# A change to a kernel

A Trainium2 kernel in Tile. Each change is traced through the code before it is run; then its result is given, and at the end why.

## The inputs

From the reference program:

~~~python
D_MODEL = 1024
BATCH = 1
SEQ = 1024
DEPTH = 1
D_MIX = D_MODEL
D_A = D_MIX // 2
D_B = D_MIX - D_A
HEADS_A = 4
HEAD_DIM_A = D_A // HEADS_A
HEADS_B = 8
CHUNK = 128
CONV_B_WIDTH = 31
D_FF = 2816
CONV_F_WIDTH = 3
D_IN = 2 * D_A + 2 * D_B
LN_EPS = 1e-5
DEEPNORM_ALPHA = (2.0 * DEPTH) ** 0.25
DEEPNORM_BETA = (8.0 * DEPTH) ** -0.25
kernel_name = "hybrid_sgu_conformer_convffn_deepnorm"
_first_inputs = setup_inputs
_narrow_inputs = setup_inputs
~~~

The reference program's inputs, by name, type and shape:

~~~text
x: float32 [1, 1024, 1024]
w_in: float32 [1024, 2048]
b_in: float32 [2048]
ln_a_g: float32 [4, 128]
ln_a_b: float32 [4, 128]
w_spatial: float32 [4, 128, 128]
b_spatial: float32 [4, 128]
conv_b_w: float32 [31, 512]
conv_b_b: float32 [512]
ln_b_g: float32 [512]
ln_b_b: float32 [512]
w_out: float32 [1024, 1024]
b_out: float32 [1024]
ln1_g: float32 [1024]
ln1_b: float32 [1024]
w_up: float32 [1024, 5632]
conv_f_w: float32 [3, 5632]
conv_f_b: float32 [5632]
w_down: float32 [2816, 1024]
ln2_g: float32 [1024]
ln2_b: float32 [1024]
~~~

## The kernel

This version passes the check below. Parts that the changes do not touch are left out, as marked.

~~~python
import numpy as np
import concourse.bacc as bacc
import concourse.bass as bass
import concourse.tile as tile
from concourse import mybir
from concourse.bass_utils import run_bass_kernel_spmd
from concourse.masks import make_identity
F32 = mybir.dt.float32
F32R = mybir.dt.float32r
AF = mybir.ActivationFunctionType
ALU = mybir.AluOpType
PSUM = bass.MemoryType.PSUM
P = 128
D = 1024
S = 1024
KT = D // P
NF = 22
KW = 31
PAD = KW - 1
EPS = 1e-5
ALPHA = 2.0 ** 0.25
NP = NF // 2
NOFF = 6
PRIO = 400
UA = 4
MORE = 24
FILL = 17
C_BIN = 0
C_LAG = C_BIN + 16
C_LAB = C_LAG + 4
C_CBW = C_LAB + 4
C_CBB = C_CBW + 4 * KW
C_LBG = C_CBB + 4
C_LBB = C_LBG + 4
C_CFW = C_LBB + 4
C_CFB = C_CFW + 2 * NF * 3
C_END = C_CFB + 2 * NF
def build(tc, xT, x, w_in, w_out, w_up, w_down, cvec, wsT, rows, bsp, out):
    nc = tc.nc
    ts = lambda i, n: slice(i * n, (i + 1) * n)
    with tc.tile_pool(name="const", bufs=1) as cp, tc.tile_pool(name="w", bufs=1) as wp, tc.tile_pool(
        name="a", bufs=16
    ) as ap_, tc.tile_pool(name="b", bufs=16) as bp, tc.tile_pool(name="raw", bufs=6) as rawp, tc.tile_pool(
        name="xr", bufs=8
    ) as xp, tc.tile_pool(name="r", bufs=3) as rp, tc.tile_pool(
        name="st", bufs=3
    ) as stp, tc.tile_pool(name="mm", bufs=2, space=PSUM) as mmp, tc.tile_pool(
        name="d", bufs=1, space=bass.MemoryType.DRAM
    ) as dp:
        cv = cp.tile([P, C_END], F32, name="cv")
        ident = cp.tile([P, P], F32, name="ident")
        def col(i):
            return cv[:, i : i + 1]
        def A(dt, name, shape=(P, 1024)):
            return ap_.tile(list(shape), dt, tag="A", name=name)
        def load(src, name):
            t = rawp.tile([P, 1024], F32, tag="raw", name=name)
            nc.sync.dma_start(t, src)
            return t
        last_pool = [None]
        def split(raw, hi, lo, hi_eng, lo_eng):
            if hi_eng is nc.scalar:
                nc.scalar.copy(hi, raw)
            else:
                hi_eng.tensor_copy(hi, raw)
            lo_eng.tensor_tensor(out=lo, in0=raw, in1=hi.bitcast(F32), op=ALU.subtract)
            if lo_eng is nc.gpsimd:
                last_pool[0] = nc.cur_bb.bb.instructions[-1]
        def wsplit(raw, name, lo_eng=None):
            hi = wp.tile([P, 1024], F32R, tag="whi", name=f"{name}h", bufs=2)
            lo = wp.tile([P, 1024], F32R, tag="wlo", name=f"{name}l", bufs=2)
            split(raw, hi, lo, nc.scalar, lo_eng or nc.gpsimd)
            return hi, lo
        epst = cp.tile([P, 1], F32, name="epst")
        x1d, xb, braw = {}, {}, []
        def xop(name, pool=None):
            if pool is None:
                return [[A(F32R, f"{name}{q}{i}", (P, 2, 512)) for i in range(2)] for q in "hl"]
            return [
                [pool.tile([P, 2, 512], F32R, tag="B", name=f"{name}{q}{i}") for i in range(2)] for q in "hl"
            ]
        def rstd_row(mv, name, shift):
            ve = stp.tile([P, 4], F32, tag="row", name=f"row{name}", bufs=4)
            hv, sd, y, t = (ve[:, i : i + 1] for i in range(4))
            v = nc.vector
            nc.scalar.activation(sd, mv[:, 1:2], AF.Sqrt, bias=epst)
            v.tensor_scalar(out=hv, in0=mv[:, 1:2], scalar1=-0.5, scalar2=-0.5 * EPS, op0=ALU.mult, op1=ALU.add)
            v.reciprocal(y, sd)
            v.scalar_tensor_tensor(out=t, in0=y, scalar=hv, in1=y, op0=ALU.mult, op1=ALU.mult)
            v.scalar_tensor_tensor(out=y, in0=t, scalar=1.5, in1=y, op0=ALU.add, op1=ALU.mult)
            if not shift:
                return y, None
            v.scalar_tensor_tensor(out=sd, in0=mv[:, 0:1], scalar=-1.0, in1=y, op0=ALU.mult, op1=ALU.mult)
            return y, sd
        def rstd(var, mu, n, name):
            hv, y, t, nb = (
                stp.tile([P, n], F32, tag=f"{q}{n}", name=f"{q}{name}", bufs=2) for q in ("hv", "y", "t", "nb")
# ... lines 98 to 107 left out
        with tc.tile_pool(name="ps", bufs=2, space=PSUM) as psp:
            def misc(name, shape=(P, 512)):
                return psp.tile(list(shape), F32, tag="misc", name=name)
# ... lines 111 to 113 left out
            warm = rawp.tile([P, 1024], F32, tag="raw", name="warm")
            warmr = wp.tile([P, 1024], F32R, tag="whi", name="warmr", bufs=2)
            nc.vector.memset(warm[:, 0:512], 0.0)
            nc.vector.tensor_copy(warmr[:, 0:512], warm[:, 0:512])
            wps = psp.tile([P, 512], F32, tag="cacc", name="warmps")
            for _ in range(6):
                nc.tensor.matmul(wps, warmr[:, 0:P], warmr[:, 0:512], start=True, stop=True)
            def raw_w(i):
                w_raw[i] = rawp.tile([P, 1024], F32, tag="raw", name=f"wr{i}")
                w_hl[i] = (
                    wp.tile([P, 1024], F32R, tag="whi", name=f"w{i}h", bufs=2),
                    wp.tile([P, 1024], F32R, tag="wlo", name=f"w{i}l", bufs=2),
                )
            def part_w(i, a, b, eng):
                nc.sync.dma_start(w_raw[i][:, a:b], w_in[order[i]][:, a:b])
                split(w_raw[i][:, a:b], w_hl[i][0][:, a:b], w_hl[i][1][:, a:b], nc.scalar, eng)
            def part_x(k, a, b):
                if a == 0:
                    xraw[k] = A(F32, f"xraw{k}")
                    xhi[k] = bp.tile([P, 1024], F32R, tag="B", name=f"xhi{k}")
                    xlo[k] = bp.tile([P, 1024], F32R, tag="B", name=f"xlo{k}")
                nc.sync.dma_start(xraw[k][:, a:b], xT[k][:, a:b])
                split(xraw[k][:, a:b], xhi[k][:, a:b], xlo[k][:, a:b], nc.scalar, nc.vector)
# ... lines 137 to 152 left out
            for j in range(4):
                t = xp.tile([P, PAD + S], F32, tag="x", name=f"ybin{j}")
                nc.gpsimd.memset(t[:, 0:PAD], 0.0)
                ybin.append(t)
            wraw = rp.tile([P, 2, 4, P], F32, tag="R", name="wsraw")
            whl = rp.tile([P, 2, 4, P], F32R, tag="R", name="wshl")
            ones = cp.tile([P, P], F32, name="ones")
            onesr = cp.tile([P, P], F32R, name="onesr")
            def spatial_setup():
# ... lines 162 to 174 left out
                for h in range(4):
# ... lines 176 to 178 left out
                    )
            def mm_steps(ps, w, ks, rhs_hi, rhs_lo, halves=(0, 1)):
                hi, lo = w
                for k in ks:
                    for wt, xt, first in ((hi, rhs_hi, True), (hi, rhs_lo, False), (lo, rhs_hi, False)):
                        for hf in halves:
                            nc.tensor.matmul(
                                ps[hf] if isinstance(ps, list) else ps[:, ts(hf, 512)], wt[:, ts(k, P)], xt(k, hf),
                                start=first and k == 0, stop=(not first) and wt is lo and k == KT - 1,
                            )
# ... lines 189 to 191 left out
            def conv_part(j, hf):
                xin, off = ybin[j], hf * 512
                n = next(i for i, p in enumerate(pairs) if (j, hf) in p)
                if n not in ptile:
                    ptile[n] = [
                        xp.tile([P, 1054], F32, tag="x", name=f"part{n}_{i}")[:, 0:1024].rearrange(
# ... lines 198 to 214 left out
            def conv(j, hf):
                xin, off = ybin[j], hf * 512
                acc = psp.tile([P, 512], F32, tag="cacc", name=f"acc{j}_{hf}")
# ... lines 218 to 252 left out
            def fill(n):
                for _ in range(min(n, left[0])):
                    if not next(queue, False):
                        break
                    left[0] -= 1
            yb_hl = {}
            def ln_b(hf):
                assert all((j, hf) in done for j in range(4))
                xn = []
                for c in range(2):
                    if hf == 0:
                        xn.append(A(F32, f"xn{hf}_{c}", (P, 2, 512)))
                    else:
                        xn.append(wp.tile([P, 2, 512], F32, tag=("whi", "wlo")[c], name=f"xn{hf}_{c}", bufs=2))
                xn = [xn[c // 2][:, c % 2] for c in range(4)]
                st = stp.tile([P, 4, 6], F32, tag="bst", name=f"bst{hf}")
                mv = stp.tile([P, 4, 2], F32, tag="bmv", name=f"bmv{hf}")
# ... lines 270 to 294 left out
            def sgu_norm(hs):
                st = stp.tile([P, 16, 6], F32, tag="ast", name=f"ast{hs[0]}", bufs=1)
                mv = stp.tile([P, 16, 2], F32, tag="amv", name=f"amv{hs[0]}", bufs=1)
# ... lines 298 to 347 left out
            def glu(j, pg, pa):
                sg = A(F32, f"sg{j}")
                nc.scalar.activation(sg, pg, AF.Sigmoid, bias=col(C_BIN + 12 + j))
                for i, p in enumerate(pa if isinstance(pa, list) else [pa]):
                    n = 512 if isinstance(pa, list) else 1024
                    nc.vector.scalar_tensor_tensor(
                        out=ybin[j][:, PAD + i * n : PAD + (i + 1) * n], in0=p, scalar=col(C_BIN + 8 + j),
                        in1=sg[:, ts(i, n)], op0=ALU.add, op1=ALU.mult,
                    )
            def prefetch(i):
                if i < 16:
                    w_raw[i] = load(w_in[order[i]], f"wr{i}")
            def presplit(i):
                if i < 16:
                    w_hl[i] = wsplit(w_raw[i], f"w{i}")
            pss = {}
            pss[0] = mmp.tile([P, 1024], F32, tag="mm", name="ps0")
# ... lines 365 to 378 left out
            for i in range(2, 16):
# ... lines 380 to 382 left out
                ps = mmp.tile([P, 1024], F32, tag="mm", name=f"ps{i}")
# ... lines 384 to 406 left out
                else:
                    h = ct
                    with tc.high_priority(offset=PRIO):
                        if h < UA:
                            us[h] = A(F32, f"u{h}")
                        else:
                            us[h] = xp.tile([P, PAD + S], F32, tag="x", name=f"u{h}")[:, 0:1024]
# ... lines 414 to 430 left out
            def load_wo(k, lo_eng):
                raw = load(w_out[k], f"wor{k}")
                if k == korder[0]:
                    wo[k] = wsplit(raw, f"wo{k}", lo_eng)
                    return
                hi = bp.tile([P, 1024], F32R, tag="B", name=f"woh{k}")
                lo = bp.tile([P, 1024], F32R, tag="B", name=f"wol{k}")
                split(raw, hi, lo, nc.scalar, lo_eng)
                wo[k] = (hi, lo)
# ... lines 440 to 451 left out
            brow = rp.tile([P, 1024], F32, tag="R", name="brow")
# ... lines 453 to 455 left out
            def load_res(s):
                t = xp.tile([P, PAD + S], F32, tag="x", name=f"xres{s}")
                nc.sync.dma_start(t[:, 0:1024], x[s])
                with tc.issue_after(last_pool[0]):
                    nc.gpsimd.tensor_tensor(out=t[:, 0:1024], in0=t[:, 0:1024], in1=brow, op=ALU.add)
                xs_[s] = t[:, 0:1024]
            for s in range(4):
                load_res(s)
            g1 = rp.tile([P, 1024], F32, tag="R", name="g1row")
            b1 = rp.tile([P, 1024], F32, tag="R", name="b1row")
            nc.sync.dma_start(g1, rows[1:2].broadcast_to([P, 1024]))
            nc.sync.dma_start(b1, rows[2:3].broadcast_to([P, 1024]))
            def ytile(k, s):
                j, hf, so = k % 4, s // 4, s % 4
                if k < 4:
                    return [t[:, j % 2, ts(so, P)] for t in ya_hl[j // 2, hf]]
                return [t[j // 2][:, j % 2, ts(so, P)] for t in yb_hl[hf]]
            def out_steps(po, s, k, first, last):
                yh, yl = ytile(k, s)
                wh, wl = wo[k]
                for i, (a, b) in enumerate(((yh, wh), (yh, wl), (yl, wh))):
                    for hf in range(2):
                        nc.tensor.matmul(
                            po[:, ts(hf, 512)], a, b[:, ts(hf, 512)], start=first and i == 0, stop=last and i == 2
                        )
            def ln_rows(t, ps, name, shift=True):
                st = stp.tile([P, 2, 6], F32, tag="lst", name=f"lst{name}")
                mv = stp.tile([P, 2], F32, tag="lmv", name=f"lmv{name}")
                nc.vector.scalar_tensor_tensor(out=t, in0=t, scalar=ALPHA, in1=ps, op0=ALU.mult, op1=ALU.add)
                for i in range(2):
                    nc.vector.bn_stats(st[:, i], t[:, ts(i, 512)])
                nc.vector.bn_aggr(mv, st)
                return (*rstd_row(mv, name, shift), mv[:, 0:1])
# ... lines 489 to 501 left out
            def keep_x1(s):
                x1d[s] = dp.tile([P, D], F32, name=f"x1d{s}")
                nc.sync.dma_start(x1d[s], xs_[s])
            def x1_T(s):
                so = s % 4
                if so == 0:
                    xb[0, 0], xb[1, 0] = xop("b11"), xop("b21")
                    braw.extend(rawp.tile([P, 2, 512], F32, tag="raw", name=f"braw{i}") for i in range(2))
                t = xs_[s]
                for g in range(2):
                    tp = psp.tile([P, 4, P], F32, tag=("misc", "cacc")[g], name=f"x1t{s}_{g}")
# ... lines 513 to 522 left out
            for s in range(2):
                po[s] = mmp.tile([P, 1024], F32, tag="mm", name=f"po{s}")
            for n, k in enumerate(korder):
                for s in range(2):
                    out_steps(po[s], s, k, n == 0, n == KT - 1)
            with tc.high_priority(offset=PRIO):
                for _ in lnb1:
                    pass
            for s in range(2):
                ln1(s, po[s])
            for s in range(2, 8):
                if s >= 4:
                    load_res(s)
                po[s] = mmp.tile([P, 1024], F32, tag="mm", name=f"po{s}")
                for n, k in enumerate(korder):
                    out_steps(po[s], s, k, n == 0, n == KT - 1)
                    if s >= 4 and n == 3:
                        x1_T(s - 4)
                ln1(s, po[s])
            up0 = []
            for i in range(2):
                up0.append(wsplit(load(w_up[i * NF], f"ur{i}"), f"u{i}"))
        hd = {}
        ups, uw = {}, {}
        def unit_ps(f, pool, tag):
            ups[f] = [pool.tile([P, 1024], F32, tag=tag, name=f"up{q}{f}", bufs=2) for q in "gv"]
        def prod(out, w, x, first, last):
            for k in range(4):
                for i, (a, b) in enumerate(((0, 0), (0, 1), (1, 0))):
                    nc.tensor.matmul(
                        out, w[a][:, ts(k, P)], x[b][k // 2][:, k % 2],
                        start=first and k == 0 and i == 0, stop=last and k == 3 and i == 2,
                        skip_group_check=True,
                    )
        def conv3(ct, ps, c, halves=((0, 1024),)):
            w = lambda k: col(C_CFW + 3 * ct + k)
            for a, b in halves:
                nc.scalar.activation(c[:, a:b], ps[:, a:b], AF.Identity, bias=col(C_CFB + ct), scale=w(2))
                for k, sh in ((1, 1), (0, 2)):
                    o = max(a, sh)
                    nc.vector.scalar_tensor_tensor(
                        out=c[:, o:b], in0=ps[:, o - sh : b - sh], scalar=w(k), in1=c[:, o:b], op0=ALU.mult,
                        op1=ALU.add,
                    )
        def gate_tile(f, halves=((0, 1024),)):
            cg = rp.tile([P, 1024], F32, tag="R", name=f"cg{f}")
            conv3(f, ups[f][0], cg, halves)
            nc.scalar.activation(cg, cg, AF.Silu)
            return cg
        def value_tile(f, cg, halves=((0, 1024),)):
            cval = rp.tile([P, 1024], F32, tag="R", name=f"cv{f}")
            conv3(NF + f, ups[f][1], cval, halves)
            nc.vector.tensor_tensor(out=cg, in0=cg, in1=cval, op=ALU.mult)
            hd[f] = dp.tile([P, S], F32, name=f"hd{f}")
            nc.sync.dma_start(hd[f], cg)
        raws = {}
        def xt(name):
            return xp.tile([P, PAD + S], F32, tag="x", name=name)[:, 0:1024]
        def load_unit(f):
            if f < NF:
                raws[f] = []
                for i in range(2):
                    t = xt(f"ur{f}_{i}")
                    nc.sync.dma_start(t, w_up[f + i * NF])
                    raws[f].append(t)
        def op_tile(name, n):
            if n % 2:
                t = wp.tile([P, 1024], F32R, tag=("whi", "wlo")[n // 2 % 2], name=name, bufs=2)
            else:
                t = A(F32R, name)
            return t[:, 0:512], t[:, 512:1024]
        nop = [0]
        def split_op(raw, name):
            hi, lo = op_tile(name, nop[0])
            nop[0] += 1
            split(raw, hi, lo, nc.scalar, nc.gpsimd)
            return hi, lo
        def prep_unit(f):
            if f >= NF:
                return
            (g, v), tt = raws[f], nc.vector.tensor_tensor
            a11, a12, a21, a22 = g[:, 0:512], g[:, 512:1024], v[:, 0:512], v[:, 512:1024]
            sa, sb = xt(f"sa{f}"), xt(f"sb{f}")
            s1, s2, s3, s4 = sa[:, 0:512], sa[:, 512:1024], sb[:, 0:512], sb[:, 512:1024]
            w = uw[f] = {}
            w[1] = split_op(a11, f"wa{f}")
            w[2] = split_op(a12, f"wb{f}")
            tt(out=s1, in0=a21, in1=a22, op=ALU.add)
            tt(out=s2, in0=s1, in1=a11, op=ALU.subtract)
            w[6] = split_op(s2, f"ws2{f}")
            w[5] = split_op(s1, f"ws1{f}")
            tt(out=s3, in0=a11, in1=a21, op=ALU.subtract)
            w[7] = split_op(s3, f"ws3{f}")
            tt(out=s4, in0=a12, in1=s2, op=ALU.subtract)
            w[3] = split_op(s4, f"ws4{f}")
            w[4] = split_op(a22, f"wd{f}")
        def unit(f):
            z, y = ups[f][0][:, 0:512], ups[f][0][:, 512:1024]
            x, w22 = ups[f][1][:, 0:512], ups[f][1][:, 512:1024]
            w = uw[f]
            sa = rawp.tile([P, 1024], F32, tag="raw", name=f"pa{f}")
            sb = rawp.tile([P, 1024], F32, tag="raw", name=f"pb{f}")
            p1, u2, p5 = sa[:, 0:512], sa[:, 512:1024], sb[:, 0:512]
            v = nc.vector.tensor_tensor
            prod(x, w[1], xb[0, 0], True, False)
            prod(z, w[2], xb[1, 0], True, True)
            nc.scalar.copy(p1, x)
            prod(x, w[6], xt_[2], False, False)
            v(out=z, in0=z, in1=p1, op=ALU.add)
            prod(y, w[5], xt_[1], True, False)
            nc.scalar.copy(u2, x)
            prod(x, w[7], xt_[3], False, False)
            nc.scalar.copy(p5, y)
            prod(y, w[3], xb[1, 1], False, True)
            v(out=w22, in0=x, in1=p5, op=ALU.add)
            v(out=y, in0=y, in1=u2, op=ALU.add)
            prod(x, w[4], xt_[4], False, True)
        xt_ = {}
        with tc.tile_pool(name="tx", bufs=2, space=PSUM) as txp:
# ... lines 642 to 644 left out
            def x1_T2(s):
# ... lines 646 to 648 left out
                for g in range(2):
                    tp = txp.tile([P, 4, P], F32, tag=f"tx{g}", name=f"x1u{s}_{g}")
                    for c in range(4):
                        nc.tensor.transpose(tp[:, c], t[:, ts(g * 4 + c, P)], ident)
                    for i in range(2):
                        split(
                            tp[:, 2 * i : 2 * i + 2], xb[g, 1][0][i][:, :, sl], xb[g, 1][1][i][:, :, sl],
                            nc.scalar, nc.vector,
                        )
                    tps.append(tp)
                return tps
            def x1_sums(s, tps):
                sl = ts(s % 4, P)
                ta, tb = (xt(f"tq{s}_{i}").rearrange("p (a c d) -> p a c d", a=2, c=4) for i in range(2))
                t1, t2, t3, t4 = ta[:, 0], ta[:, 1], tb[:, 0], tb[:, 1]
                tt = nc.vector.tensor_tensor
                for i in range(2):
                    q = slice(2 * i, 2 * i + 2)
                    raw = braw[i][:, :, sl]
                    tt(out=t1[:, q], in0=tps[0][:, q], in1=raw, op=ALU.subtract)
                    tt(out=t2[:, q], in0=tps[1][:, q], in1=t1[:, q], op=ALU.subtract)
                    tt(out=t3[:, q], in0=t2[:, q], in1=raw, op=ALU.subtract)
                    tt(out=t4[:, q], in0=xb[1, 0][0][i][:, :, sl].bitcast(F32), in1=t2[:, q], op=ALU.subtract)
                    tt(out=t4[:, q], in0=t4[:, q], in1=xb[1, 0][1][i][:, :, sl].bitcast(F32), op=ALU.add)
                for n, t in ((2, t2), (1, t1), (3, t3), (4, t4)):
                    for i in range(2):
                        split(
                            t[:, 2 * i : 2 * i + 2], xt_[n][0][i][:, :, sl], xt_[n][1][i][:, :, sl],
                            nc.scalar, nc.gpsimd,
                        )
            unit_ps(0, mmp, "mm")
            def first_steps(q, hf, ks):
                for k in ks:
                    for n, (a, b) in enumerate(((0, 0), (0, 1), (1, 0))):
                        nc.tensor.matmul(
                            ups[0][q][:, ts(hf, 512)], up0[q][a][:, ts(k, P)], xb[k // 4, hf][b][k % 4 // 2][:, k % 2],
                            start=k == 0 and n == 0, stop=k == KT - 1 and n == 2,
                        )
            load_unit(1)
            tps = {}
            for q in range(2):
                for k in range(KT):
                    first_steps(q, 0, [k])
                    if q == 0 and k in (0, 2, 4):
                        tps[4 + k // 2] = x1_T2(4 + k // 2)
                        x1_sums(4 + k // 2, tps[4 + k // 2])
                    if q == 1 and k == 5:
                        tps[7] = x1_T2(7)
                        x1_sums(7, tps[7])
            for q in range(2):
                first_steps(q, 1, range(KT))
            prep_unit(1)
            hv = ((0, 512), (512, 1024))
            value_tile(0, gate_tile(0, hv), hv)
        wops, hops, xr_, wsum = {}, {}, {}, {}
        blocks = [
            ((2, 3), (0,)), ((0, 1), (0, 1)), ((2, 3), (1, 2)), ((0, 1), (2, 3)), ((2, 3), (3, 4)), ((0, 1), (4, 5)),
            ((2, 3), (5, 6)), ((0, 1), (6, 7)), ((2, 3), (7, 8)), ((0, 1), (8,)),
        ] + [((p,), (9, 10)) for p in (0, 1, 2, 3)]
        def sum_prep(kp):
            w0, w1 = (load(w_down[2 * kp + i], f"dq{i}_{kp}") for i in range(2))
            tt = nc.vector.tensor_tensor
            b11, b12, b21, b22 = w0[:, 0:512], w0[:, 512:1024], w1[:, 0:512], w1[:, 512:1024]
            tt(out=b11, in0=b12, in1=b11, op=ALU.subtract)
            tt(out=b12, in0=b22, in1=b12, op=ALU.subtract)
            tt(out=b22, in0=b22, in1=b11, op=ALU.subtract)
            tt(out=b21, in0=b21, in1=b22, op=ALU.subtract)
            wsum[kp] = []
            for i, w in enumerate((w0, w1)):
                hi = rawp.tile([P, 1024], F32R, tag="raw", name=f"dsh{i}_{kp}")
                lo = w.bitcast(F32R)
                split(w, hi, lo, nc.scalar, nc.gpsimd)
                for q, t in (("h", hi), ("l", lo)):
                    d = dp.tile([P, 1024], F32, name=f"ds{q}{i}_{kp}")
                    nc.sync.dma_start(d, t.bitcast(F32))
                    wsum[kp].append(d)
        def wop_prep(kp):
            ops = []
            for i, d in enumerate(wsum[kp]):
                t = A(F32R, f"ds{kp}_{i}")
                nc.sync.dma_start(t.bitcast(F32), d)
                ops.append((t[:, 0:512], t[:, 512:1024]))
            b0 = rawp.tile([P, 512], F32, tag="raw", name=f"db0_{kp}")
            nc.sync.dma_start(b0, w_down[2 * kp][:, 0:512])
            b1 = load(w_down[2 * kp + 1], f"db1_{kp}")
            h0 = A(F32R, f"dh0_{kp}", (P, 2, 512))
            split(b0, h0[:, 0], h0[:, 1], nc.scalar, nc.gpsimd)
            if kp % 3 == 2:
                h1, l1 = (bp.tile([P, 1024], F32R, tag="B", name=f"d{q}1_{kp}") for q in "hl")
            else:
                h1, l1 = (wp.tile([P, 1024], F32R, tag=f"w{q}", name=f"d{q[0]}1_{kp}", bufs=2) for q in ("hi", "lo"))
            split(b1, h1, l1, nc.scalar, nc.gpsimd)
            (t1h, t3h), (t1l, t3l), (t4h, t2h), (t4l, t2l) = ops
            wops[kp] = {
                1: (h0[:, 0], h0[:, 1]), 2: (h1[:, 0:512], l1[:, 0:512]), 3: (h1[:, 512:1024], l1[:, 512:1024]),
                5: (t1h, t1l), 6: (t2h, t2l), 7: (t3h, t3l), 4: (t4h, t4l),
            }
        hset = {}
        def hop_prep(n):
            pairs_, ks = blocks[n]
            c0 = pairs_[0] // 2 * 256
            nk = len(ks)
            raw = []
            for i in range(2):
                t = rawp.tile([P, 2, nk, 256], F32, tag="raw", name=f"hr{n}_{i}")
                for j, kp in enumerate(ks):
                    nc.sync.dma_start(
                        t[:, :, j], hd[2 * kp + i].rearrange("p (m c) -> p m c", m=2)[:, :, c0 : c0 + 256]
                    )
                raw.append(t)
            a11, a21, a12, a22 = raw[0][:, 0], raw[0][:, 1], raw[1][:, 0], raw[1][:, 1]
            ss = [rawp.tile([P, 2, nk, 256], F32, tag="raw", name=f"hs{n}_{i}") for i in range(2)]
            s1, s2, s4 = ss[0][:, 0], ss[0][:, 1], ss[1][:, 0]
            tt = nc.vector.tensor_tensor
            tt(out=s1, in0=a21, in1=a22, op=ALU.add)
            tt(out=a21, in0=a11, in1=a21, op=ALU.subtract)
            tt(out=s2, in0=s1, in1=a11, op=ALU.subtract)
            tt(out=s4, in0=a12, in1=s2, op=ALU.subtract)
            op = lambda q: bp.tile([P, 2, nk, 256], F32R, tag="B", name=f"ho{n}_{q}")
            o = [op(i) for i in range(7)]
            split(raw[0], o[0], o[1], nc.scalar, nc.gpsimd)
            split(raw[1], o[2], o[3], nc.scalar, nc.gpsimd)
            split(ss[0], o[4], o[5], nc.scalar, nc.gpsimd)
            split(s4, o[6][:, 0], o[6][:, 1], nc.scalar, nc.gpsimd)
            return {
                1: (o[0][:, 0], o[1][:, 0]), 7: (o[0][:, 1], o[1][:, 1]), 2: (o[2][:, 0], o[3][:, 0]),
                4: (o[2][:, 1], o[3][:, 1]), 5: (o[4][:, 0], o[5][:, 0]), 6: (o[4][:, 1], o[5][:, 1]),
                3: (o[6][:, 0], o[6][:, 1]),
            }
        def down_prep(n):
            for kp in blocks[n][1]:
                if kp not in wops:
                    wop_prep(kp)
            key = (blocks[n][0][0] // 2, blocks[n][1])
            if key not in hset:
                hset[key] = hop_prep(n)
            hops[n] = hset[key]
        def load_x1(s):
            xr_[s] = xt(f"x1r{s}")
            nc.sync.dma_start(xr_[s], x1d[s])
        with tc.tile_pool(name="un", bufs=2, space=PSUM) as unp:
            for f in range(1, NF):
                unit_ps(f, *((unp, "un") if f % 2 else (mmp, "mm")))
                load_unit(f + 1)
                unit(f)
                prep_unit(f + 1)
                for kp in range(NP):
                    if 2 + kp * 9 // 5 == f:
                        sum_prep(kp)
                if f == NF - 1:
                    down_prep(0)
                    for t in (2, 6, 3, 7, 0, 4, 1, 5):
                        load_x1(t)
                    down_prep(1)
                value_tile(f, gate_tile(f))
        with tc.tile_pool(name="dn", bufs=4, space=PSUM) as dnp:
            g2 = rp.tile([P, 1024], F32, tag="R", name="g2row")
            b2 = rp.tile([P, 1024], F32, tag="R", name="b2row")
            nc.sync.dma_start(g2, rows[3:4].broadcast_to([P, 1024]))
            nc.sync.dma_start(b2, rows[4:5].broadcast_to([P, 1024]))
            xy = [mmp.tile([P, 1024], F32, tag="mm", name=f"xy{i}") for i in range(2)]
            zs, zused, touched = {}, set(), set()
            def down_prod(bank, n, ks, q, j, first, last):
                for i, kp in enumerate(ks):
                    for c, (a, b) in enumerate(((0, 0), (0, 1), (1, 0))):
                        nc.tensor.matmul(
                            bank, hops[n][q][a][:, i, ts(j, P)], wops[kp][q][b],
                            start=first and i == 0 and c == 0, stop=last and i == len(ks) - 1 and c == 2,
                            skip_group_check=True,
                        )
            def accum(bank, s, hf, out=None):
                dst = xr_[s][:, ts(hf, 512)]
                if (s, hf) in touched:
                    nc.vector.tensor_tensor(out=dst if out is None else out, in0=bank, in1=dst, op=ALU.add)
                else:
                    touched.add((s, hf))
                    nc.vector.scalar_tensor_tensor(out=dst, in0=dst, scalar=ALPHA, in1=bank, op0=ALU.mult, op1=ALU.add)
            def step(n, q, i):
                pairs_, ks = blocks[n]
                p = pairs_[i]
                b = xy[p % 2]
                x, y = b[:, 0:512], b[:, 512:1024]
                j = p % 2
                end = n == len(blocks) - 1
                if q == 2:
                    if p not in zs:
                        zs[p] = dnp.tile([P, 512], F32, tag="dn", name=f"z{p}")
                    fin = ks[-1] == NP - 1
                    down_prod(zs[p], n, ks, 2, j, p not in zused, fin)
                    zused.add(p)
                    if fin:
                        accum(zs[p], p, 0)
                    return
                down_prod(y if q in (5, 3) else x, n, ks, q, j, q in (1, 5), q in (4, 3))
                if q == 1:
                    accum(x, p, 0)
                if q == 6:
                    accum(x, p, 1)
                if q == 5:
                    accum(y, p + 4, 1)
                if q == 3:
                    accum(y, p, 1)
                if q == 7:
                    accum(x, p + 4, 1, y if end else None)
                if q == 4:
                    accum(x, p + 4, 0, x if end else None)
            def stats(s, srcs):
                st = stp.tile([P, 2, 6], F32, tag="fst", name=f"fst{s}")
                mv = stp.tile([P, 2], F32, tag="lmv", name=f"fmv{s}")
                for hf in range(2):
                    nc.vector.bn_stats(st[:, hf], srcs[hf])
                nc.vector.bn_aggr(mv, st)
                return mv
            def finish(s):
                t = xr_[s]
                mv = stats(s, [t[:, ts(hf, 512)] for hf in range(2)])
                r, nb = rstd_row(mv, f"l2_{s}", True)
                cuts = [(0, 512), (512, 1024)] if s == 3 else [(0, 1024)]
                for a, b in cuts:
                    nc.scalar.activation(t[:, a:b], t[:, a:b], AF.Identity, bias=nb, scale=r)
                    nc.gpsimd.tensor_tensor(out=t[:, a:b], in0=t[:, a:b], in1=g2[:, a:b], op=ALU.mult)
                    nc.gpsimd.tensor_tensor(out=t[:, a:b], in0=t[:, a:b], in1=b2[:, a:b], op=ALU.add)
                    nc.sync.dma_start(out[s][:, a:b], t[:, a:b])
            def finish_last(s, srcs):
                t = xr_[s]
                mv = stats(s, srcs)
                r, _ = rstd_row(mv, f"l2_{s}", False)
                for hf in range(2):
                    nc.vector.scalar_tensor_tensor(
                        out=srcs[hf], in0=srcs[hf], scalar=mv[:, 0:1], in1=g2[:, ts(hf, 512)], op0=ALU.subtract,
                        op1=ALU.mult,
                    )
                for hf in range(2):
                    nc.vector.scalar_tensor_tensor(
                        out=t[:, ts(hf, 512)], in0=srcs[hf], scalar=r, in1=b2[:, ts(hf, 512)], op0=ALU.mult, op1=ALU.add
                    )
                    nc.sync.dma_start(out[s][:, ts(hf, 512)], t[:, ts(hf, 512)])
            for n, (pairs_, ks) in enumerate(blocks):
                if n + 1 < len(blocks):
                    down_prep(n + 1)
                if len(pairs_) == 2:
                    seq = "1a1b5a5b6a6b7a7b3a3b4a4b2a2b" if n == 0 else "1a1b2a2b6a6b5a5b7a7b3a4a4b3b"
                else:
                    seq = "1a5a6a3a7a2a4a"
                for q, i in zip(seq[0::2], seq[1::2]):
                    step(n, int(q), "ab".index(i))
                if ks[-1] == NP - 1:
                    p = pairs_[0]
                    finish(p)
                    if n < len(blocks) - 1:
                        finish(p + 4)
                    else:
                        finish_last(p + 4, [xy[p % 2][:, ts(hf, 512)] for hf in range(2)])
def kernel(**inputs):
    a = {n: np.asarray(v, np.float32) for n, v in inputs.items()}
    c = np.ascontiguousarray
    def cols(v):
        return v.reshape(-1, P).T
    cvec = np.concatenate(
        [
            cols(a["b_in"]),
            cols(a["ln_a_g"]),
            cols(a["ln_a_b"]),
            a["conv_b_w"].reshape(KW, 4, P).transpose(2, 1, 0).reshape(P, 4 * KW),
            cols(a["conv_b_b"]),
            cols(a["ln_b_g"]),
            cols(a["ln_b_b"]),
            a["conv_f_w"].reshape(3, 2 * NF, P).transpose(2, 1, 0).reshape(P, 6 * NF),
            cols(a["conv_f_b"]),
        ],
        axis=1,
    )
    x = a["x"].reshape(S, D)
    arrays = {
        "xT": c(x.T).reshape(KT, P, S),
        "x": c(x).reshape(KT, P, D),
        "w_in": c(a["w_in"].reshape(KT, P, 16, P).transpose(2, 1, 0, 3)).reshape(16, P, 1024),
        "w_out": c(a["w_out"]).reshape(KT, P, D),
        "w_up": c(a["w_up"].reshape(KT, P, 2 * NF, P).transpose(2, 1, 0, 3)).reshape(2 * NF, P, 1024),
        "w_down": c(a["w_down"]).reshape(NF, P, D),
        "cvec": c(cvec),
        "wsT": c(a["w_spatial"].transpose(2, 0, 1)),
        "rows": np.stack([a["b_out"], a["ln1_g"], a["ln1_b"], a["ln2_g"], a["ln2_b"]]),
        "bsp": c(a["b_spatial"]).reshape(1, 512),
    }
    nc = bacc.Bacc("TRN2", target_bir_lowering=False, num_devices=1, dynamic_dma_scratch_size=1024)
    aps = [nc.dram_tensor(f"in_{n}", v.shape, F32, kind="ExternalInput").ap() for n, v in arrays.items()]
    out = nc.dram_tensor("out_y", (KT, P, D), F32, kind="ExternalOutput").ap()
    with tile.TileContext(nc, schedule_with_timeline_sim=True) as tc:
        build(tc, *aps, out)
    r = run_bass_kernel_spmd(nc, [{f"in_{n}": v for n, v in arrays.items()}], core_ids=[0])
    return r.results[0]["out_y"].reshape(1, S, D)
~~~

## The check

Each version is built for the chip and then run in the instruction-level simulator with its race detector on. The run must end, and the outputs must be finite and agree with the reference within bounds. A version can fail by a data race, a semaphore race, a deadlock, NaN or inf, wrong values, a read of memory that it has not written, or a refusal by the build. The simulator fills memory that was never written with NaN and refuses most reads of bytes that still belong to an earlier tile. Tile gives a tile its slot at its first write; tiles of one tag take their slots in the order in which the code first writes them, while other ready work may be reordered; a deadlock over slots is found when the kernel is built. The race detector takes semaphore waits and drains, with what follows from them, as order. Queue order serves between TensorE's matmuls and transposes, except in the row-tile case below; on another engine it does not order a compute instruction's write after an earlier compute instruction's read, whatever the distance. It also counts as data races, when nothing orders them, two engines on one PSUM bank and 32-partition quadrant, reads included; two matmuls from different row tiles of one tiling mode into one bank and quadrant; and two Pool instructions in which different Q7 cores both read or both write the same 16 partitions, the cores being counted from each operand's start partition. A wait on an engine's compute instruction covers its earlier compute instructions. Most reads of SBUF or PSUM bytes last written under another tensor's name are refused, padding included.

## Change 1, to the kernel above

~~~diff
--- before.py
+++ after.py
@@ -573,9 +573,10 @@
             cval = rp.tile([P, 1024], F32, tag="R", name=f"cv{f}")
             conv3(NF + f, ups[f][1], cval, halves)
             nc.vector.tensor_tensor(out=cg, in0=cg, in1=cval, op=ALU.mult)
+            last_mul[0] = nc.cur_bb.bb.instructions[-1]
             hd[f] = dp.tile([P, S], F32, name=f"hd{f}")
             nc.sync.dma_start(hd[f], cg)
-        raws = {}
+        raws, last_mul = {}, [None]
         def xt(name):
             return xp.tile([P, PAD + S], F32, tag="x", name=name)[:, 0:1024]
         def load_unit(f):
@@ -700,19 +701,24 @@
             prep_unit(1)
             hv = ((0, 512), (512, 1024))
             value_tile(0, gate_tile(0, hv), hv)
-        wops, hops, xr_, wsum = {}, {}, {}, {}
+        wops, hops, xr_, wsum, draw, hraw, hset = {}, {}, {}, {}, {}, {}, {}
         blocks = [
             ((2, 3), (0,)), ((0, 1), (0, 1)), ((2, 3), (1, 2)), ((0, 1), (2, 3)), ((2, 3), (3, 4)), ((0, 1), (4, 5)),
             ((2, 3), (5, 6)), ((0, 1), (6, 7)), ((2, 3), (7, 8)), ((0, 1), (8,)),
-        ] + [((p,), (9, 10)) for p in (0, 1, 2, 3)]
+        ] + [((p,), (9, 10)) for p in range(4)]
+        sum_at = {2 + kp * 17 // 10: kp for kp in range(NP)}
+        def sum_load(kp):
+            with tc.high_priority(offset=PRIO):
+                draw[kp] = [load(w_down[2 * kp + i], f"dq{i}_{kp}") for i in range(2)]
         def sum_prep(kp):
-            w0, w1 = (load(w_down[2 * kp + i], f"dq{i}_{kp}") for i in range(2))
+            w0, w1 = draw[kp]
             tt = nc.vector.tensor_tensor
             b11, b12, b21, b22 = w0[:, 0:512], w0[:, 512:1024], w1[:, 0:512], w1[:, 512:1024]
-            tt(out=b11, in0=b12, in1=b11, op=ALU.subtract)
-            tt(out=b12, in0=b22, in1=b12, op=ALU.subtract)
-            tt(out=b22, in0=b22, in1=b11, op=ALU.subtract)
-            tt(out=b21, in0=b21, in1=b22, op=ALU.subtract)
+            with tc.issue_after(last_mul[0]):
+                tt(out=b11, in0=b12, in1=b11, op=ALU.subtract)
+                tt(out=b12, in0=b22, in1=b12, op=ALU.subtract)
+                tt(out=b22, in0=b22, in1=b11, op=ALU.subtract)
+                tt(out=b21, in0=b21, in1=b22, op=ALU.subtract)
             wsum[kp] = []
             for i, w in enumerate((w0, w1)):
                 hi = rawp.tile([P, 1024], F32R, tag="raw", name=f"dsh{i}_{kp}")
@@ -724,51 +730,53 @@
                     wsum[kp].append(d)
         def wop_prep(kp):
             ops = []
+            h0 = A(F32R, f"dh0_{kp}", (P, 2, 512))
+            if kp % 3 == 2:
+                h1, l1 = (bp.tile([P, 1024], F32R, tag="B", name=f"d{q}1_{kp}") for q in "hl")
+            else:
+                h1, l1 = (wp.tile([P, 1024], F32R, tag=f"w{q}", name=f"d{q[0]}1_{kp}", bufs=2) for q in ("hi", "lo"))
+            b0 = rawp.tile([P, 512], F32, tag="raw", name=f"db0_{kp}")
+            nc.sync.dma_start(b0, w_down[2 * kp][:, 0:512])
+            b1 = load(w_down[2 * kp + 1], f"db1_{kp}")
             for i, d in enumerate(wsum[kp]):
                 t = A(F32R, f"ds{kp}_{i}")
                 nc.sync.dma_start(t.bitcast(F32), d)
                 ops.append((t[:, 0:512], t[:, 512:1024]))
-            b0 = rawp.tile([P, 512], F32, tag="raw", name=f"db0_{kp}")
-            nc.sync.dma_start(b0, w_down[2 * kp][:, 0:512])
-            b1 = load(w_down[2 * kp + 1], f"db1_{kp}")
-            h0 = A(F32R, f"dh0_{kp}", (P, 2, 512))
             split(b0, h0[:, 0], h0[:, 1], nc.scalar, nc.gpsimd)
-            if kp % 3 == 2:
-                h1, l1 = (bp.tile([P, 1024], F32R, tag="B", name=f"d{q}1_{kp}") for q in "hl")
-            else:
-                h1, l1 = (wp.tile([P, 1024], F32R, tag=f"w{q}", name=f"d{q[0]}1_{kp}", bufs=2) for q in ("hi", "lo"))
             split(b1, h1, l1, nc.scalar, nc.gpsimd)
             (t1h, t3h), (t1l, t3l), (t4h, t2h), (t4l, t2l) = ops
             wops[kp] = {
                 1: (h0[:, 0], h0[:, 1]), 2: (h1[:, 0:512], l1[:, 0:512]), 3: (h1[:, 512:1024], l1[:, 512:1024]),
                 5: (t1h, t1l), 6: (t2h, t2l), 7: (t3h, t3l), 4: (t4h, t4l),
             }
-        hset = {}
-        def hop_prep(n):
+        key = lambda n: (blocks[n][0][0] // 2, blocks[n][1])
+        def hop_load(n):
+            if n >= len(blocks) or key(n) in hraw:
+                return
             pairs_, ks = blocks[n]
-            c0 = pairs_[0] // 2 * 256
-            nk = len(ks)
-            raw = []
+            c0, nk = pairs_[0] // 2 * 256, len(ks)
+            hraw[key(n)] = []
             for i in range(2):
                 t = rawp.tile([P, 2, nk, 256], F32, tag="raw", name=f"hr{n}_{i}")
                 for j, kp in enumerate(ks):
                     nc.sync.dma_start(
                         t[:, :, j], hd[2 * kp + i].rearrange("p (m c) -> p m c", m=2)[:, :, c0 : c0 + 256]
                     )
-                raw.append(t)
+                hraw[key(n)].append(t)
+        def hop_prep(n):
+            raw, nk = hraw[key(n)], len(blocks[n][1])
             a11, a21, a12, a22 = raw[0][:, 0], raw[0][:, 1], raw[1][:, 0], raw[1][:, 1]
-            ss = [rawp.tile([P, 2, nk, 256], F32, tag="raw", name=f"hs{n}_{i}") for i in range(2)]
+            o = [bp.tile([P, 2, nk, 256], F32R, tag="B", name=f"ho{n}_{i}") for i in range(7)]
+            ss = [rp.tile([P, 2 - i, nk, 256], F32, tag="R", name=f"hs{n}_{i}") for i in range(2)]
             s1, s2, s4 = ss[0][:, 0], ss[0][:, 1], ss[1][:, 0]
             tt = nc.vector.tensor_tensor
             tt(out=s1, in0=a21, in1=a22, op=ALU.add)
             tt(out=a21, in0=a11, in1=a21, op=ALU.subtract)
             tt(out=s2, in0=s1, in1=a11, op=ALU.subtract)
             tt(out=s4, in0=a12, in1=s2, op=ALU.subtract)
-            op = lambda q: bp.tile([P, 2, nk, 256], F32R, tag="B", name=f"ho{n}_{q}")
-            o = [op(i) for i in range(7)]
             split(raw[0], o[0], o[1], nc.scalar, nc.gpsimd)
+            split(ss[0], o[4], o[5], nc.scalar, nc.gpsimd)
             split(raw[1], o[2], o[3], nc.scalar, nc.gpsimd)
-            split(ss[0], o[4], o[5], nc.scalar, nc.gpsimd)
             split(s4, o[6][:, 0], o[6][:, 1], nc.scalar, nc.gpsimd)
             return {
                 1: (o[0][:, 0], o[1][:, 0]), 7: (o[0][:, 1], o[1][:, 1]), 2: (o[2][:, 0], o[3][:, 0]),
@@ -776,13 +784,14 @@
                 3: (o[6][:, 0], o[6][:, 1]),
             }
         def down_prep(n):
+            if n >= len(blocks):
+                return
             for kp in blocks[n][1]:
                 if kp not in wops:
                     wop_prep(kp)
-            key = (blocks[n][0][0] // 2, blocks[n][1])
-            if key not in hset:
-                hset[key] = hop_prep(n)
-            hops[n] = hset[key]
+            if key(n) not in hset:
+                hset[key(n)] = hop_prep(n)
+            hops[n] = hset[key(n)]
         def load_x1(s):
             xr_[s] = xt(f"x1r{s}")
             nc.sync.dma_start(xr_[s], x1d[s])
@@ -791,10 +800,14 @@
                 unit_ps(f, *((unp, "un") if f % 2 else (mmp, "mm")))
                 load_unit(f + 1)
                 unit(f)
+                if f in sum_at:
+                    sum_load(sum_at[f])
+                if f == NF - 1:
+                    hop_load(0)
+                    hop_load(1)
                 prep_unit(f + 1)
-                for kp in range(NP):
-                    if 2 + kp * 9 // 5 == f:
-                        sum_prep(kp)
+                if f - 1 in sum_at:
+                    sum_prep(sum_at[f - 1])
                 if f == NF - 1:
                     down_prep(0)
                     for t in (2, 6, 3, 7, 0, 4, 1, 5):
@@ -802,13 +815,10 @@
                     down_prep(1)
                 value_tile(f, gate_tile(f))
         with tc.tile_pool(name="dn", bufs=4, space=PSUM) as dnp:
-            g2 = rp.tile([P, 1024], F32, tag="R", name="g2row")
-            b2 = rp.tile([P, 1024], F32, tag="R", name="b2row")
-            nc.sync.dma_start(g2, rows[3:4].broadcast_to([P, 1024]))
-            nc.sync.dma_start(b2, rows[4:5].broadcast_to([P, 1024]))
             xy = [mmp.tile([P, 1024], F32, tag="mm", name=f"xy{i}") for i in range(2)]
-            zs, zused, touched = {}, set(), set()
-            def down_prod(bank, n, ks, q, j, first, last):
+            zs, touched, sums = {}, set(), {}
+            def down_prod(bank, n, q, j, first, last):
+                ks = blocks[n][1]
                 for i, kp in enumerate(ks):
                     for c, (a, b) in enumerate(((0, 0), (0, 1), (1, 0))):
                         nc.tensor.matmul(
@@ -816,30 +826,33 @@
                             start=first and i == 0 and c == 0, stop=last and i == len(ks) - 1 and c == 2,
                             skip_group_check=True,
                         )
-            def accum(bank, s, hf, out=None):
+            def accum(bank, s, hf, sm=None, out=None):
                 dst = xr_[s][:, ts(hf, 512)]
-                if (s, hf) in touched:
+                first = (s, hf) not in touched
+                touched.add((s, hf))
+                if first or sm is not None:
+                    nc.vector.scalar_tensor_tensor(
+                        out=dst, in0=dst, scalar=ALPHA if first else 1.0, in1=bank, op0=ALU.mult, op1=ALU.add,
+                        **({} if sm is None else {"accum_out": sm}),
+                    )
+                else:
                     nc.vector.tensor_tensor(out=dst if out is None else out, in0=bank, in1=dst, op=ALU.add)
-                else:
-                    touched.add((s, hf))
-                    nc.vector.scalar_tensor_tensor(out=dst, in0=dst, scalar=ALPHA, in1=bank, op0=ALU.mult, op1=ALU.add)
             def step(n, q, i):
                 pairs_, ks = blocks[n]
                 p = pairs_[i]
                 b = xy[p % 2]
                 x, y = b[:, 0:512], b[:, 512:1024]
-                j = p % 2
-                end = n == len(blocks) - 1
+                fin, end = ks[-1] == NP - 1, n == len(blocks) - 1
+                sm = lambda k: sums[p][:, k : k + 1] if fin and not end else None
                 if q == 2:
-                    if p not in zs:
+                    first = p not in zs
+                    if first:
                         zs[p] = dnp.tile([P, 512], F32, tag="dn", name=f"z{p}")
-                    fin = ks[-1] == NP - 1
-                    down_prod(zs[p], n, ks, 2, j, p not in zused, fin)
-                    zused.add(p)
+                    down_prod(zs[p], n, 2, p % 2, first, fin)
                     if fin:
-                        accum(zs[p], p, 0)
+                        accum(zs[p], p, 0, None if end else sm(0))
                     return
-                down_prod(y if q in (5, 3) else x, n, ks, q, j, q in (1, 5), q in (4, 3))
+                down_prod(y if q in (5, 3) else x, n, q, p % 2, q in (1, 5), q in (4, 3))
                 if q == 1:
                     accum(x, p, 0)
                 if q == 6:
@@ -847,30 +860,63 @@
                 if q == 5:
                     accum(y, p + 4, 1)
                 if q == 3:
-                    accum(y, p, 1)
+                    accum(y, p, 1, sm(1))
                 if q == 7:
-                    accum(x, p + 4, 1, y if end else None)
+                    accum(x, p + 4, 1, sm(3), y if end else None)
                 if q == 4:
-                    accum(x, p + 4, 0, x if end else None)
-            def stats(s, srcs):
-                st = stp.tile([P, 2, 6], F32, tag="fst", name=f"fst{s}")
-                mv = stp.tile([P, 2], F32, tag="lmv", name=f"fmv{s}")
-                for hf in range(2):
-                    nc.vector.bn_stats(st[:, hf], srcs[hf])
-                nc.vector.bn_aggr(mv, st)
-                return mv
-            def finish(s):
+                    accum(x, p + 4, 0, sm(2), x if end else None)
+            def load_rows():
+                rows_ = [rp.tile([P, 1024], F32, tag="R", name=f"{q}2row") for q in "gb"]
+                for i, t in enumerate(rows_):
+                    nc.sync.dma_start(t, rows[3 + i : 4 + i].broadcast_to([P, 1024]))
+                return rows_
+            def affine(s, r, nb, cuts=((0, 1024),)):
                 t = xr_[s]
-                mv = stats(s, [t[:, ts(hf, 512)] for hf in range(2)])
-                r, nb = rstd_row(mv, f"l2_{s}", True)
-                cuts = [(0, 512), (512, 1024)] if s == 3 else [(0, 1024)]
                 for a, b in cuts:
                     nc.scalar.activation(t[:, a:b], t[:, a:b], AF.Identity, bias=nb, scale=r)
                     nc.gpsimd.tensor_tensor(out=t[:, a:b], in0=t[:, a:b], in1=g2[:, a:b], op=ALU.mult)
                     nc.gpsimd.tensor_tensor(out=t[:, a:b], in0=t[:, a:b], in1=b2[:, a:b], op=ALU.add)
                     nc.sync.dma_start(out[s][:, a:b], t[:, a:b])
-            def finish_last(s, srcs):
-                t = xr_[s]
+            def finish(p):
+                sm = sums[p].rearrange("p (s h) -> p s h", s=2)
+                v = nc.vector
+                mn, ve, hv, sd, y, t = (
+                    stp.tile([P, 2], F32, tag=f"fin{q}", name=f"fin{q}{p}", bufs=2) for q in range(6)
+                )
+                v.tensor_tensor(out=mn, in0=sm[:, :, 0], in1=sm[:, :, 1], op=ALU.add)
+                v.tensor_scalar(out=mn, in0=mn, scalar1=-1.0 / D, scalar2=None, op0=ALU.mult)
+                sq = rp.tile([P, 1024], F32, tag="R", name=f"sq{p}")
+                for i in range(2):
+                    nc.scalar.activation(
+                        sq, xr_[p + 4 * i], AF.Square, bias=mn[:, i : i + 1], accum_out=ve[:, i : i + 1]
+                    )
+                nc.scalar.activation(sd, ve, AF.Sqrt, bias=epst, scale=1.0 / D)
+                v.tensor_scalar(
+                    out=hv, in0=ve, scalar1=-0.5 / D, scalar2=-0.5 * EPS, op0=ALU.mult, op1=ALU.add
+                )
+                v.reciprocal(y, sd)
+                v.tensor_tensor(out=t, in0=y, in1=y, op=ALU.mult)
+                v.tensor_tensor(out=t, in0=t, in1=hv, op=ALU.mult)
+                v.scalar_tensor_tensor(out=y, in0=t, scalar=1.5, in1=y, op0=ALU.add, op1=ALU.mult)
+                v.tensor_tensor(out=t, in0=mn, in1=y, op=ALU.mult)
+                affine(p, y[:, 0:1], t[:, 0:1])
+                xt4 = xr_[p + 4]
+                v.scalar_tensor_tensor(out=xt4, in0=xt4, scalar=mn[:, 1:2], in1=g2, op0=ALU.add, op1=ALU.mult)
+                nc.scalar.activation(xt4, xt4, AF.Copy, scale=y[:, 1:2])
+                nc.gpsimd.tensor_tensor(out=xt4, in0=xt4, in1=b2, op=ALU.add)
+                nc.sync.dma_start(out[p + 4], xt4)
+            def stats(s, srcs):
+                st = stp.tile([P, 2, 6], F32, tag="fst", name=f"fst{s}")
+                mv = stp.tile([P, 2], F32, tag="lmv", name=f"fmv{s}")
+                for hf in (1, 0):
+                    nc.vector.bn_stats(st[:, hf], srcs[hf])
+                nc.vector.bn_aggr(mv, st)
+                return mv
+            def finish_last(p):
+                mv = stats(p, [xr_[p][:, ts(hf, 512)] for hf in range(2)])
+                affine(p, *rstd_row(mv, f"l2_{p}", True), ((0, 512), (512, 1024)))
+                s, t = p + 4, xr_[p + 4]
+                srcs = [xy[p % 2][:, ts(hf, 512)] for hf in range(2)]
                 mv = stats(s, srcs)
                 r, _ = rstd_row(mv, f"l2_{s}", False)
                 for hf in range(2):
@@ -884,21 +930,27 @@
                     )
                     nc.sync.dma_start(out[s][:, ts(hf, 512)], t[:, ts(hf, 512)])
             for n, (pairs_, ks) in enumerate(blocks):
-                if n + 1 < len(blocks):
-                    down_prep(n + 1)
-                if len(pairs_) == 2:
-                    seq = "1a1b5a5b6a6b7a7b3a3b4a4b2a2b" if n == 0 else "1a1b2a2b6a6b5a5b7a7b3a4a4b3b"
+                hop_load(n + 2)
+                down_prep(n + 1)
+                if n == len(blocks) - 4:
+                    down_prep(n + 2)
+                    g2, b2 = load_rows()
+                if n == 0:
+                    seq = "1a1b5a5b6a6b7a7b3a3b4a4b2a2b"
+                elif len(pairs_) == 2:
+                    seq = "1a1b2a2b6a6b5a5b7a7b3a4a4b3b"
+                elif n < len(blocks) - 1:
+                    seq = "1a5a6a3a7a2a4a"
                 else:
-                    seq = "1a5a6a3a7a2a4a"
+                    seq = "2a1a5a6a3a7a4a"
+                if ks[-1] == NP - 1:
+                    sums[pairs_[0]] = stp.tile([P, 4], F32, tag="fsm", name=f"fsm{n}")
                 for q, i in zip(seq[0::2], seq[1::2]):
                     step(n, int(q), "ab".index(i))
-                if ks[-1] == NP - 1:
-                    p = pairs_[0]
-                    finish(p)
-                    if n < len(blocks) - 1:
-                        finish(p + 4)
-                    else:
-                        finish_last(p + 4, [xy[p % 2][:, ts(hf, 512)] for hf in range(2)])
+                if n == len(blocks) - 1:
+                    finish_last(pairs_[0])
+                elif ks[-1] == NP - 1:
+                    finish(pairs_[0])
 def kernel(**inputs):
     a = {n: np.asarray(v, np.float32) for n, v in inputs.items()}
     c = np.ascontiguousarray
~~~

### Trace

1. Hunks in order.
 - `value_tile` records `last_mul[0]`; `last_mul` is created beside `raws`.
 - New dicts; `sum_at`; `sum_load` (tag raw, priority PRIO) is split from `sum_prep`, whose four subtractions sit in `tc.issue_after(last_mul[0])`.
 - `wop_prep`: tile() calls and the two `w_down` loads move ahead of the `ds` loads.
 - `hop_load` is split from `hop_prep`; `ss` moves from tag raw to tag R, and `ss[1]` shrinks to one plane.
 - The unit loop issues loads one trip early; rows `g2`, `b2` load at block 10.
 - `accum` gains `accum_out` into `sums` (tag fsm); new `finish` (tags fin0..fin5, R), `affine`, `finish_last`; the final block starts with q=2.

2. `last_mul`. `sum_at` keys are 2+kp*17//10: 2,3,5,7,8,10,12,13,15,17,19, eleven distinct values, so no kp is lost. `sum_prep` runs at key+1, 3 to 20, always inside `range(1, NF)`. At f=3 `last_mul[0]` holds the multiply of `value_tile(2)`, a vector instruction, as are the four subtractions. That multiply needs nothing from a later `sum_prep`, so the edge makes no cycle.

3. Do raw's 6 slots suffice when keys are adjacent? At f=3: dq of kp 0 (2), `pa3`,`pb3` (2), dq of kp 1 (2) make 6. `dsh0_0` must wait for `pa3` or `pb3`. Their readers are `v(out=z, in0=z, in1=p1...)`, `w22` and `y`, all inside `unit(3)`, which needs no raw beyond its own pair. Then `dsh` goes in, is stored to DRAM and is freed, and `pa4` follows. The raised priority cannot reorder first writes in one tag. No cycle.

4. At f=21: `pa21`,`pb21`, then `hr0_*`, `hr1_*` (6 in all). `db0_0`,`db1_0` take the pa/pb slots after unit 21; `db0_1`,`db1_1` take those of `hr0` or `db_0`, freed by splits. The loads read `hd[0..3]`, stored by units 0 to 3. `hd[20]`,`hd[21]` are first read by `hop_load(10)` at n=8, after `value_tile(21)`.

5. Raw in the block loop, middle trip n=5: `hr6` held (2), `hop_load(7)` (2), `wop_prep(6)` db pair (2) = 6. The previous db pair is freed by splits. At n=9 `wop_prep(9)` then `wop_prep(10)` need db pairs in turn: kp 9's splits write A and whi/wlo slots. kp 9 needs the whi/wlo of kp 6, last used in block 7; kp 10 needs those of kp 7, last used in block 8. Both are earlier code, so it closes. At n=9 tag A holds kp 8, 9, 10 = 15 of 16.

6. Does the early `down_prep(n + 2)` at n=10 overfill B (16)? ho10 is 7 and is kept for blocks 10 and 11; ho12 is 7; kp 8's two B tiles ended in block 9. 14 fit. Among the tight trips are n=8 (ho8 7, d8 2, ho9 7 = 16) and n=9 (ho9, d8, ho10 = 16): just full, while ho8 ended in block 8. At f=21 B's 16 become free as unit 21 ends, and ho0 plus ho1 need 14.

7. Tag R, 3 slots. At f=21 the first writes are hs0_0, hs0_1, hs1_0, hs1_1, cg21, cv21. Each hs tile ends at its split into B, which depends on no cg21. cg20 and cv20 end with their store and multiply. In the loop each hop_prep takes two, then lets them go. At n=10: hs12_0, hs12_1, then `g2`, `b2`, held to the end. Would a later hs be starved? After n=10 every key is in `hset`: `down_prep(12)` and `(13)` only look up. `sq0`, `sq1`, `sq2` use the third slot one after another. No wait cycle.

8. Are keys and shapes right? key(10)=key(11)=(0,(9,10)), key(12)=key(13)=(1,(9,10)). `hop_load(11)` and `(13)` return at once, and `hop_load(14)` is caught by the length test. `hops[n]` is set for all 14 blocks. `s4` is `[P,nk,256]` from `ss[1][:, 0]`, matching `o[6][:, 0]`; the subtractions keep their order, so s1 reads a21 before a21 is overwritten.

9. `wop_prep` reordering. First writes in A are still ds0..ds3, then h0; `b0` and `b1` are loaded before their splits. `wsum[10]` is complete at f=20, before any `wop_prep`.

10. `accum`. For blocks 10 to 12 the sequence is 1,5,6,3,7,2,4. Last writes: (p,0) at q=2 with sm(0); (p,1) at q=3 after q=6, sm(1); (p+4,1) at q=7 after q=5, sm(3); (p+4,0) at q=4, sm(2). Each sum is thus attached to the final update of its half, all four columns are written, and `touched` is already set, so the scalar is 1.0. One input is PSUM and one SBUF, within the one-PSUM-input limit. That `accum_out` sums the result along the row is what the code relies on; the Trainium skill's VectorE scalar-operand page treats the accumulator output as a row-wise companion output and shows no contrary rule for this form.

11. Last block, "2a1a5a6a3a7a4a", end true, every sm None. x gets 1,6,7,4 with start on 1; y gets 5,3 with start on 5. `out=y` at q=7 comes after y's read at q=3. z3's last product comes first and is added to (3,0), q=1 adds later; addition commutes. `finish_last` reads `xr_[3]` after both, and `xy[1]` halves after q=7 and q=4.

12. z start flags: `first = p not in zs` is read before the insertion, as `zused` did. Each z has its own bank, so no start clears a neighbour.

13. `finish` arithmetic. `sums` viewed (s h): s=0 is row tile p, s=1 is p+4. mn = -sum/1024; Square with bias mn gives (x-mean)^2, whose sum is ve; sd = sqrt(ve/D+eps); hv = -0.5(ve/D+eps); y = (hv/sd^2+1.5)/sd; t = mn*y = -mean*rstd, the bias in `affine`. For p+4: (x-mean)*g2, times rstd, plus b2. Right. `Copy` takes a `[P,1]` scale; the Trainium skill's ScalarE activation-table page says pointer scales and the accumulator output work whichever table is read. All fin tiles are fully written (ve columns 0 and 1) before being read.

14. Ordering in `finish`: statistics written and read back to back on one engine are a hazard without a wait, but these are Tile-tracked tiles, so the waits are generated. No raw semaphore is added. GpSimd operands are SBUF only.

15. Is the unwritten `fsm13` a fault? Nothing reads it, and a slot is given only at a first write. Nothing printed shows a refusal.

16. Space. Big tags: A 65536, B 65536, raw 24576, x 8*4224=33792, R 12288, w 16384 = 218112 B. Printed constants are about 2912, and statistics, with guesses for rstd, about 2300: near 223300 of 229376 less 1024 scratch. Growth is 6*2*32+3*32 = 480 B. The left-out setup lines may hold small constants, so the total cannot be fully formed; growth is small.

17. Left-out bodies (conv, ln1, ln_b, x1_T and others) are not altered. PSUM stays at mm 4 banks plus dn 4.

18. Weighing: no fault found. The riskiest new accesses are the early hop loads and hs tiles in R, closed by `if key(n) not in hset` (no hs after the rows) and by the splits in `hop_prep`. Next is `accum_out` on the final updates, closed by the order 1,5,6,3,7,2,4. The forecast is a pass; what doubt remains lies in space and in builder rules for the accumulator form.

Verdict before the run: it passes the check (chance of passing: 87 in 100).

### Result

The version passed the check. It also gave the right result on a Trainium2 chip.

## Why change 1 passed

A near version deadlocked:

~~~text
DeadlockException: Deadlock detected!
Tile hs12_1_7557 (needed by I-7561, InstTensorTensor from kernel.py::776) is waiting for a slot of tag 'R' of pool 'r' (bufs=3); all of that tag's slots are held by b2row_7410, g2row_7409, hs12_0_7556.
If the tiles on a line above must be live at the same time, raise bufs= for their tag or give some of them another tag.
  line 988, in kernel: with tile.TileContext(nc, schedule_with_timeline_sim=True) as tc:
~~~

From that version to this one:

~~~diff
--- before.py
+++ after.py
@@ -933,5 +933,6 @@
                 hop_load(n + 2)
                 down_prep(n + 1)
-                if n == len(blocks) - 5:
+                if n == len(blocks) - 4:
+                    down_prep(n + 2)
                     g2, b2 = load_rows()
                 if n == 0:
~~~

Tag `R` has three slots. `hop_prep` needs two at once: `s4`, in `hs{n}_1`, is computed from `s2`, in `hs{n}_0`, and `hs{n}_0` is still read by its split after that. `g2` and `b2` come from the same tag and stay live until the end. Once the rows are in, only one slot is left, so no further `hop_prep` may follow.

`blocks` has 14 entries. Here the rows load at n=10, after `down_prep(n + 2)` has built the operands of block 12, the last new key. At n=11, `if key(n) not in hset` finds that key, and n=12 asks for block 13, which shares it. The one remaining slot then serves `sq0`, `sq1` and `sq2` in turn.

The near version loaded the rows at n=9, without the early `down_prep`. Block 11 shares block 10's key, so the next `hop_prep` came at n=11 for block 12. That matches the message: `hs12_1` waits for a slot while `b2row`, `g2row` and `hs12_0` hold all three. `hs12_0` cannot be released before `s4` is written into `hs12_1`, and the rows have later readers. The rule comes from the code (`bufs=3` and the live ranges) and from the message.

The trace in hindsight. The forecast was right. Step 7 decided it: "hs12_0, hs12_1, then `g2`, `b2`", with only lookups after n=10; step 8's shared keys support it. Step 10 is false where it says the scalar-operand page "treats the accumulator output as a row-wise companion output": that page gives no such description; another page of the Trainium skill gives the Vector engine a per-partition accumulator for a fused reduction. The other counts recomputed agree: 16 `B` tiles at n=8 and n=9, 14 at n=10, 15 in `A`, 218112 bytes of large tags, 480 of growth.

Step 6's "B's 16 become free as unit 21 ends" rests on left-out lines, and step 16's statistics total is partly a guess. The pass settles the doubts about space and the builder's acceptance of `accum_out`; the chip run gave the right result too.

To carry over. When long-lived tiles share a tag with temporaries that need two slots at once, count the slots left after the long-lived tiles' first write and, if fewer than two are left, check that every later call that would allocate those temporaries is a cache lookup.
